# A change to a kernel

A Trainium2 kernel in Tile. Each change is traced through the code before it is run; then its result is given, and at the end why.

## The inputs

From the reference program:

~~~python
D_MODEL = 1024
BATCH = 1
SEQ = 1024
DEPTH = 2
CTX_LEN = 256
GRID_W = 64
ROPE_BASE = 10000.0
NORM_EPS = 1e-6
NEG_INF = -1e30
A_HEADS = 8
A_KV_HEADS = 2
A_HEAD_DIM = 64
A_WIDTH = A_HEADS * A_HEAD_DIM
A_KV_WIDTH = A_KV_HEADS * A_HEAD_DIM
WINDOW = 128
A_BLOCK = 128
B_GROUPS = 8
B_WIDTH = D_MODEL // 2
B_GROUP_DIM = B_WIDTH // B_GROUPS
CHUNK = 128
EVEN_MIX = A_WIDTH + B_WIDTH
EVEN_SPLITS = [A_WIDTH, A_WIDTH + A_KV_WIDTH, A_WIDTH + 2 * A_KV_WIDTH,
               A_WIDTH + 2 * A_KV_WIDTH + B_WIDTH, A_WIDTH + 2 * A_KV_WIDTH + 2 * B_WIDTH]
EVEN_IN = A_WIDTH + 2 * A_KV_WIDTH + 2 * B_WIDTH + EVEN_MIX
C_HEADS = 16
C_NOPE = 64
C_ROPE = 32
C_V = 64
Q_RANK = 256
KV_RANK = 128
C_WIDTH = C_HEADS * C_V
ODD_SPLITS = [Q_RANK, Q_RANK + KV_RANK, Q_RANK + KV_RANK + C_ROPE]
ODD_IN = Q_RANK + KV_RANK + C_ROPE + C_WIDTH
Q_BLOCK = 128
N_EVEN = (DEPTH + 1) // 2
N_ODD = DEPTH // 2
kernel_name = 'hybrid_dit_window_gmlp_mla'
_drawn_inputs = setup_inputs
def setup_inputs(seed: int = 0) -> dict:
    key = jax.random.key(seed)
    ks = jax.random.split(key, 24)
    f32 = jnp.float32
    def nrm(k, shape, s=1.0):
        return jax.random.normal(k, shape, f32) * s
    def w(k, shape, fan_in, g=1.0):
        return nrm(k, shape, g * fan_in ** -0.5)
    def gain(k, shape):
        return 1.0 + nrm(k, shape, 0.05)
    return {
        'x': nrm(ks[0], (BATCH, SEQ, D_MODEL)),
        'c': nrm(ks[1], (BATCH, D_MODEL)),
        'ctx': nrm(ks[2], (BATCH, CTX_LEN, D_MODEL)),
        'c_ctx': nrm(ks[3], (D_MODEL,)),
        'norm_g': gain(ks[4], (DEPTH, D_MODEL)),
        'w_ada': w(ks[5], (DEPTH, D_MODEL, 3 * D_MODEL), D_MODEL, 0.5),
        'b_ada': nrm(ks[6], (DEPTH, 3 * D_MODEL), 0.02),
        'w_in0': w(ks[7], (N_EVEN, D_MODEL, EVEN_IN), D_MODEL),
        'sink0': nrm(ks[8], (N_EVEN, A_HEADS), 0.5),
        'gm_ln_g': gain(ks[9], (N_EVEN, B_WIDTH)),
        'gm_ln_b': nrm(ks[10], (N_EVEN, B_WIDTH), 0.02),
        'gm_ws': w(ks[11], (N_EVEN, B_GROUPS, CHUNK, CHUNK), CHUNK),
        'gm_bs': 1.0 + nrm(ks[12], (N_EVEN, B_GROUPS, CHUNK), 0.02),
        'w_out0': w(ks[13], (N_EVEN, EVEN_MIX, D_MODEL), EVEN_MIX),
        'w_in1': w(ks[14], (N_ODD, D_MODEL, ODD_IN), D_MODEL),
        'q_norm': gain(ks[15], (N_ODD, Q_RANK)),
        'w_qb': w(ks[16], (N_ODD, Q_RANK, C_HEADS * (C_NOPE + C_ROPE)), Q_RANK),
        'kv_norm': gain(ks[17], (N_ODD, KV_RANK)),
        'w_kvb': w(ks[18], (N_ODD, KV_RANK, C_HEADS * (C_NOPE + C_V)), KV_RANK),
        'w_out1': w(ks[19], (N_ODD, C_WIDTH, D_MODEL), C_WIDTH),
        'final_g': gain(ks[20], (D_MODEL,)),
    }
def setup_inputs(seed=0):
    import zlib
    import numpy as np
    out = dict(_drawn_inputs(seed))
    spreads = {}
    factors = {'ctx': 6.076,
     'norm_g': 4.853,
     'b_ada': 4.366,
     'sink0': 8.0,
     'gm_ln_g': 8.0,
     'gm_ln_b': 8.0,
     'gm_bs': 8.0,
     'q_norm': 8.0,
     'w_qb': 3.225,
     'kv_norm': 8.0}
    for name, (base, spread) in spreads.items():
        noise = np.random.default_rng([zlib.crc32(name.encode()), seed]).standard_normal(out[name].shape)
        drawn = base * np.exp(spread * noise) if base else spread * noise
        out[name] = __import__('jax').numpy.asarray(drawn.astype(out[name].dtype))
    for name, factor in factors.items():
        out[name] = (out[name] * factor).astype(out[name].dtype)
    return out
~~~

## The kernel

This version passes the check below. Parts that the changes do not touch are left out, as marked.

~~~python
from contextlib import ExitStack
import concourse.bass as bass
import concourse.tile as tile
from concourse import mybir
from concourse.masks import make_identity
F32 = mybir.dt.float32
F32R = mybir.dt.float32r
BF16 = mybir.dt.bfloat16
AF = mybir.ActivationFunctionType
ALU = mybir.AluOpType
AX = mybir.AxisListType
PSUM = bass.MemoryType.PSUM
DRAM = bass.MemoryType.DRAM
P = 128
D = 1024
KC = D // P
TL = 1024
TC = 256
T = TL + TC
NT = T // P
NTL = TL // P
GROUPS = [(0, 512), (512, 512), (1024, 256)]
EPS = 1e-6
NEG = -1e30
PTS = 5
class Kernel:
    def __init__(self, tc, ins, out):
        self.tc = tc
        self.nc = tc.nc
        self.i = ins
        self.out = out
        self.n = 0
        self.loads = []
    def nm(self, s):
        self.n += 1
        return f"{s}_{self.n}"
    def pool(self, es, name, bufs=1, **kw):
        return es.enter_context(self.tc.tile_pool(name=name, bufs=bufs, **kw))
    def t(self, pool, shape, dt, tag, bufs=None):
        kw = {} if bufs is None else {"bufs": bufs}
        return pool.tile(shape, dt, tag=tag, name=self.nm(tag), **kw)
    def wide(self):
        return self.t(self.ps, [P, 1024], F32, "s", bufs=2)
    def bank(self):
        return self.t(self.ps, [P, 512], F32, "b", bufs=self.banks)
    def open_psum(self):
        self.es_ps = ExitStack()
        self.ps = self.pool(self.es_ps, "ps", space=PSUM)
        self.banks = 4
    def hi(self, eng, hi, src):
        nc = self.nc
        if eng == "A":
            nc.scalar.copy(hi, src)
        elif eng == "V":
            nc.vector.tensor_copy(hi, src)
        else:
            nc.gpsimd.tensor_copy(hi, src)
    def lo(self, eng, lo, src, hi):
        e = self.nc.vector if eng == "V" else self.nc.gpsimd
        e.tensor_tensor(lo, src, hi.bitcast(F32), op=ALU.subtract)
    def mm3(self, out, ah, al, bh, bl, start, stop):
        mm = self.nc.tensor.matmul
        mm(out, lhsT=ah, rhs=bh, start=start, stop=False)
        mm(out, lhsT=ah, rhs=bl, start=False, stop=False)
        mm(out, lhsT=al, rhs=bh, start=False, stop=stop)
    def rstd(self, v, n):
        nc = self.nc
        r = self.t(self.small, [P, n], F32, "rs_r", bufs=4)
        w = self.t(self.small, [P, n], F32, "rs_w", bufs=4)
        nc.gpsimd.tensor_tensor(r, v, self.mhalf[:, 0:n], op=ALU.pow)
        nc.vector.tensor_tensor(w, r, r, op=ALU.mult)
        nc.vector.tensor_tensor(w, w, v, op=ALU.mult)
        nc.vector.tensor_scalar(w, w, -0.5, 1.5, op0=ALU.mult, op1=ALU.add)
        nc.vector.tensor_tensor(r, r, w, op=ALU.mult)
        return r
    def rms(self, ss, n, width):
        v = self.t(self.small, [P, n], F32, "rs_v", bufs=4)
        self.nc.vector.tensor_scalar(v, ss, 1.0 / width, EPS, op0=ALU.mult, op1=ALU.add)
        return self.rstd(v, n)
    def load(self, out, src):
        ins = self.nc.sync.dma_start(out, src)
        for prev in self.loads[-2:]:
            self.tc.add_manual_dep(ins.ins, prev.name,
                                   mybir.DependencyInfo(mybir.DependencyClass.NoSync, mybir.DependencyReason.DATA),
                                   reason="load order")
        self.loads.append(ins.ins)
        return ins
    def raw(self, src, shape, load=None):
        r = self.t(self.rawp, [P, D], F32, "raw", bufs=2)
        n = 1
        for s in shape[1:]:
            n *= s
        v = r[:, 0:n]
        if len(shape) == 3:
            v = v.rearrange("p (a b) -> p a b", a=shape[1])
        (load or self.nc.sync.dma_start)(v, src)
        return v
    def wblock(self, pool, src, kc=KC, eng=("A", "G"), load=None):
        raw = self.raw(src, [P, kc, P], load)
        step = min(4, kc)
        out = []
        for k in range(0, kc, step):
            h = self.t(pool, [P, step, P], F32R, "w_hi", bufs=4)
            l = self.t(pool, [P, step, P], F32R, "w_lo", bufs=4)
            self.hi(eng[0], h, raw[:, k:k + step])
            self.lo(eng[1], l, raw[:, k:k + step], h)
            out += [(h[:, j], l[:, j]) for j in range(step)]
        return out
    def project(self, w, xh, xl, g0, gn):
        ps = self.bank()[:, 0:gn]
        for _ in self.project_steps(ps, w, xh, xl, g0, gn, len(w)):
            pass
        return ps
    def project_steps(self, ps, w, xh, xl, g0, gn, step):
        for k, (wh, wl) in enumerate(w):
            self.mm3(ps, wh, wl, xh[:, k, g0:g0 + gn], xl[:, k, g0:g0 + gn], k == 0, k == len(w) - 1)
            if k % step == step - 1 and k < len(w) - 1:
                yield
    def silu2(self, out, ps):
        nc = self.nc
        nc.scalar.activation(out, ps, AF.Tanh, scale=0.5)
        nc.vector.scalar_tensor_tensor(out, out, 1.0, ps, op0=ALU.add, op1=ALU.mult)
    def run(self):
        nc = self.nc
        with ExitStack() as es:
            self.cp = cp = self.pool(es, "const")
            self.open_psum()
            dr = self.pool(es, "dram", space=DRAM)
            self.small = self.pool(es, "small", bufs=2)
            self.rawp = self.pool(es, "raws")
            self.ident = cp.tile([P, P], F32, name="ident")
            make_identity(nc, self.ident)
            self.ones = cp.tile([P, 64], F32, name="ones")
            nc.vector.memset(self.ones, 1.0)
            self.identb = cp.tile([P, P], BF16, name="identb")
            nc.vector.tensor_copy(self.identb, self.ident)
            self.mhalf = cp.tile([P, 16], F32, name="mhalf")
            nc.vector.memset(self.mhalf, -0.5)
            self.m_prev = cp.tile([P, P], BF16, name="m_prev")
            self.m_next = cp.tile([P, P], BF16, name="m_next")
            for m, s in ((self.m_prev, 1), (self.m_next, -1)):
                nc.gpsimd.memset(m, 0.0)
                nc.gpsimd.affine_select(m, m, pattern=[[s, P]], compare_op=ALU.is_ge, fill=NEG,
                                        base=0, channel_multiplier=-s)
            self.q_d = dr.tile([512, T], F32, name="q_d")
            self.u_d = dr.tile([512, T], F32, name="u_d")
            self.y_d = dr.tile([D, T], F32, name="y_d")
            self.c_d = dr.tile([D, TL], F32, name="c_d")
            self.x1_d = dr.tile([TL, D], F32, name="x1_d")
            self.g1_d = dr.tile([D, TL], F32, name="g1_d")
            self.pe_d = dr.tile([512, TL], F32, name="pe_d")
            self.s_d = dr.tile([8, 2, TL], F32, name="s_d")
            self.r_d = dr.tile([8, 2, TL], F32, name="r_d")
            self.gate_d = dr.tile([4, 2, 512], F32, name="gate_d")
            self.aT = [cp.tile([P, 2, KC], F32, name=f"aT{l}") for l in range(2)]
            self.sT = [cp.tile([P, 2, KC], F32, name=f"sT{l}") for l in range(2)]
            self.layer0_in()
            self.layer0_out()
            self.layer1_in()
            self.layer1_attention()
            self.layer1_out()
            self.es_ps.close()
    def ada_setup(self, load):
        nc, i, cp = self.nc, self.i, self.cp
        cc = cp.tile([P, KC, 2], F32, name="cc")
        load(cc, i["ccT"])
        self.ng = cp.tile([P, 2, KC], F32, name="ng")
        load(self.ng, i["ngT"])
        self.bt = self.wap.tile([P, 3, 512], F32, name="bt", bufs=1)
        nc.gpsimd.memset(self.bt, 0.0)
        self.cs = cp.tile([P, KC, 32], F32, name="cs")
        nc.vector.memset(self.cs, 0.0)
        th = cp.tile([P, KC, 2], F32, name="cth")
        nc.scalar.activation(th, cc, AF.Tanh, scale=0.5)
        nc.vector.tensor_scalar(th, th, 0.5, 0.5, op0=ALU.mult, op1=ALU.add)
        nc.vector.tensor_tensor(self.cs[:, :, 0:2], th, cc, op=ALU.mult)
    def ada_step(self, bank, k, ps, load=None):
        nc, i = self.nc, self.i
        for h in range(2):
            wa = self.t(self.wap, [P, D], F32, "wa")
            layer, c0 = (bank, h * D) if bank < 2 else (h, 2 * D)
            (load or nc.sync.dma_start)(wa, i["w_ada"][layer, k * P:(k + 1) * P, c0:c0 + D])
            for g in (2 * h, 2 * h + 1):
                nc.tensor.matmul(ps[32 * g:32 * g + 32, 0:512], lhsT=self.cs[:, k, :],
                                 rhs=wa[:, (g % 2) * 512:(g % 2 + 1) * 512], start=k == 0, stop=k == KC - 1)
    def ada_end(self, bank, ps):
# ... lines 187 to 198 left out
        for r in range(2):
# ... lines 200 to 203 left out
            nc.vector.tensor_copy(v(self.sT[bank][:, r]), w(0))
    def gate_tile(self, pool, layer, r):
        g = self.t(pool, [P, 2, 512], F32, "gate_bc", bufs=1)
        for h in range(2):
            self.nc.sync.dma_start(g[:, h], self.gate_d[2 * layer + h, r].partition_broadcast(P))
        return g
    def layer0_in(self):
        nc, i = self.nc, self.i
        es_h = ExitStack()
        hp = self.pool(es_h, "hT0")
        hh = hp.tile([P, KC, T], F32R, name="h0h")
        hl = hp.tile([P, KC, T], F32R, name="h0l")
# ... lines 216 to 220 left out
        self.vt = kp.tile([P, NT, P], F32, name="vt")
        self.kk = [[kp.tile([P, T], F32R, name=f"k{a}{b}") for a in "hl"] for b in range(2)]
# ... lines 223 to 226 left out
        def load(g0, gn):
            xs = []
            for j in range(gn // P):
                x = self.t(xp, [P, D], F32, "x", bufs=5)
                load_(x, i["xs"][g0 + j * P:g0 + (j + 1) * P, :])
                xs.append(x)
            return xs
        def norm(xs):
            n = len(xs)
            ss = self.t(self.small, [P, 4], F32, "ss")
            for j, x in enumerate(xs):
                junk = self.t(xp, [P, D], BF16, "junk", bufs=1)
                nc.scalar.activation(junk, x, AF.Square, accum_out=ss[:, j:j + 1])
            r = self.rms(ss[:, 0:n], n, D)
            for j in range(n):
                nc.vector.tensor_scalar_mul(xs[j], xs[j], r[:, j:j + 1])
        def flip(xs, c, tp):
            for j, x in enumerate(xs):
                nc.tensor.transpose(tp[:, j * P:(j + 1) * P], x[:, c * P:(c + 1) * P], self.ident)
            return tp
        def modulate(g0, gn, c, tp):
            rr = 0 if g0 < TL else 1
            hf = self.t(xp, [P, 512], F32, "hf", bufs=3)
            nc.scalar.activation(hf[:, :gn], tp[:, :gn], AF.Identity,
                                 bias=self.sT[0][:, rr, c:c + 1], scale=self.aT[0][:, rr, c:c + 1])
            self.hi("V", hh[:, c, g0:g0 + gn], hf[:, :gn])
            self.lo("V" if c % 2 else "G", hl[:, c, g0:g0 + gn], hf[:, :gn], hh[:, c, g0:g0 + gn])
# ... lines 254 to 281 left out
        ca = rp.tile([P, TL], F32, name="ca", bufs=1)
        sa = rp.tile([P, TL], F32, name="sa", bufs=1)
# ... lines 284 to 287 left out
        def qk(w, dst, g0, gn):
            ps = self.project(w, hh, hl, g0, gn)
            d = dst[:, g0:g0 + gn]
            nc.scalar.copy(d, ps)
            if g0 < TL:
                sh = self.t(xp, [P, 512], F32, "hf", bufs=3)
                nc.vector.stream_shuffle(sh, d, swap)
                nc.gpsimd.tensor_tensor(d, d, ca[:, g0:g0 + gn], op=ALU.mult)
                nc.vector.tensor_tensor(sh, sh, sa[:, g0:g0 + gn], op=ALU.mult)
                nc.vector.tensor_tensor(d, d, sh, op=ALU.add)
        ada = [(b, k) for b in (1, 2) for k in range(KC)]
        def ada_steps(n):
            for _ in range(n):
                if not ada:
                    return
                b, k = ada.pop(0)
                if k == 0:
                    self.ada_ps = self.bank()
                self.ada_step(b, k, self.ada_ps)
                if k == KC - 1:
                    self.ada_end(b, self.ada_ps)
# ... lines 309 to 338 left out
        sg = bp.tile([P, 4, T], F32, name="sg")
        es_m = ExitStack()
        mp = self.pool(es_m, "mp", bufs=2, side="right")
        vwh = mp.tile([P, KC, 640], F32R, name="vwh", bufs=1)
        vwl = mp.tile([P, KC, 640], F32R, name="vwl", bufs=1)
        wsT = mp.tile([P, 8, P], F32, name="wsT", bufs=1)
        lng = mp.tile([P, 512], F32, name="lng", bufs=1)
        lnb = mp.tile([P, 512], F32, name="lnb", bufs=1)
        bsb = mp.tile([P, 4, P], F32, name="bsb", bufs=1)
# ... lines 348 to 361 left out
        def spatial(t, z):
            tp = self.bank()
            for g in range(8):
                o = tp[64 * (g % 2):64 * (g % 2) + 64, (g // 2) * P:(g // 2 + 1) * P]
                nc.tensor.matmul(o, lhsT=z[:, g * 64:(g + 1) * 64], rhs=wsT[:, g], start=True, stop=True)
            tv = tp.rearrange("p (a b) -> p a b", a=4)
            nc.vector.tensor_tensor(tv, tv, bsb, op=ALU.add)
            u = sg[:, :, t * P:(t + 1) * P]
            nc.vector.tensor_tensor(u, u, tv, op=ALU.mult)
            nc.sync.dma_start(self.u_d[:, t * P:(t + 1) * P].rearrange("(a p) c -> p a c", p=P), u)
# ... lines 372 to 405 left out
        self.ya = {}
        def gate(j, kind):
            if kind == "a":
                w = wa0 if j == 0 else self.wblock(wp, i["w0"][13 + j])
# ... lines 410 to 429 left out
        for _ in gate(0, "a"):
# ... lines 431 to 434 left out
        for n, _ in enumerate(self.attention0(ap)):
# ... lines 436 to 442 left out
    def load_wo(self):
        self.es_wo = ExitStack()
        wop = self.pool(self.es_wo, "wo")
        self.woh = wop.tile([P, KC, D], F32R, name="woh")
        self.wol = wop.tile([P, KC, D], F32R, name="wol")
        for k in range(KC):
            raw = self.raw(self.i["w_out0"][k * P:(k + 1) * P, :], [P, D])
            self.hi("A", self.woh[:, k], raw)
            self.lo("G", self.wol[:, k], raw, self.woh[:, k])
    def attention0(self, ap):
        nc, i = self.nc, self.i
        scale = 64 ** -0.5
        nsink = ap.tile([P, 8], F32, name="nsink", bufs=1)
        nc.sync.dma_start(nsink, i["sink"].partition_broadcast(P))
        sink = ap.tile([P, 8], F32, name="sink", bufs=1)
        nc.vector.tensor_copy(sink, nsink)
        nc.vector.tensor_scalar_mul(nsink, nsink, -1.0)
        def queries(hp):
            qf = self.t(ap, [P, T], F32, "qf", bufs=1)
            nc.sync.dma_start(qf, self.q_d[hp * P:(hp + 1) * P, :])
            out = []
            for e in range(2):
                r, o = slice(64 * e, 64 * e + 64), slice(64 - 64 * e, 128 - 64 * e)
                qs = self.t(ap, [P, T], F32R, "qs", bufs=3)
                self.hi("A", qs[r], qf[r])
                self.lo("V", qs[o], qf[r], qs[r])
                out.append(qs)
            return out
# ... lines 471 to 503 left out
        def back(p, tiles):
            n = len(tiles)
            pt = self.t(ap, [P, 5, P], F32, "pt")
            for a in range(0, n, 4):
                m = min(4, n - a)
                tp = self.bank()
                for j in range(m):
                    nc.tensor.transpose(tp[:, j * P:(j + 1) * P], p[:, (a + j) * P:(a + j + 1) * P], self.ident)
                e = nc.scalar.copy if a == 0 else nc.vector.tensor_copy
                e(pt[:, a:a + m], tp[:, 0:m * P].rearrange("p (a b) -> p a b", a=m))
            return pt
        def av(hp, qt, pts, tiles, acc):
            o = (qt % 2) * P
            for j, kt in enumerate(tiles):
                for e in range(2):
                    nc.tensor.matmul(acc[64 * e:64 * e + 64, o:o + P],
                                     lhsT=self.vt[:, kt, (hp // 2) * 64:(hp // 2) * 64 + 64],
                                     rhs=pts[e][:, j], start=j == 0, stop=j == len(tiles) - 1)
            if qt % 2:
                cols = slice((qt - 1) * P, (qt + 1) * P)
                y = self.ya[hp][:, cols]
                nc.vector.scalar_tensor_tensor(y, acc[:, 0:2 * P], 0.5, y, op0=ALU.mult, op1=ALU.mult)
                nc.sync.dma_start(self.y_d[hp * P:(hp + 1) * P, cols], y)
        pend, pts, accs = [], {}, {}
        def finish(u):
            hp, qt, e, p, tiles = u
            pts[e] = back(p, tiles)
            if e == 1:
                if qt % 2 == 0:
                    accs[0] = self.bank()
                av(hp, qt, pts, tiles, accs[0])
        qn = queries(0)
        for hp in range(4):
# ... lines 537 to 548 left out
    def layer0_out(self):
        nc, i = self.nc, self.i
        es = ExitStack()
# ... lines 552 to 597 left out
        for t in range(NT):
            cur = (t, *front(t))
            if t == 0:
# ... lines 601 to 603 left out
                self.h1h = hp.tile([P, KC, T], F32R, name="h1h")
                self.h1l = hp.tile([P, KC, T], F32R, name="h1l")
# ... lines 606 to 611 left out
    def layer1_in(self):
# ... lines 613 to 615 left out
        self.qnh = lp.tile([P, 2, TL], F32R, name="qnh")
        self.qnl = lp.tile([P, 2, TL], F32R, name="qnl")
        self.kvh = lp.tile([P, T], F32R, name="kvh")
        self.kvl = lp.tile([P, T], F32R, name="kvl")
        self.pk = lp.tile([P, T], F32, name="pk")
        qn = lp.tile([P, 2], F32, name="qn")
        kn = lp.tile([P, 1], F32, name="kn")
# ... lines 623 to 625 left out
        cct = rp.tile([P, TL], F32, name="cct", bufs=1)
        sct = rp.tile([P, TL], F32, name="sct", bufs=1)
        def gates(js):
            for j in js:
                w = self.wblock(gp, i["w1g"][j])
                for g0, gn in GROUPS[:2]:
                    ps = self.project(w, self.h1h, self.h1l, g0, gn)
                    gg = self.t(gp, [P, 512], F32, "gg")
                    self.silu2(gg, ps)
                    nc.sync.dma_start(self.g1_d[j * P:(j + 1) * P, g0:g0 + gn], gg)
        gates([0, 1])
        es = ExitStack()
        ip = self.pool(es, "in1", bufs=2)
        wh = ip.tile([P, KC, 416], F32R, name="w1h", bufs=1)
        wl = ip.tile([P, KC, 416], F32R, name="w1l", bufs=1)
# ... lines 641 to 678 left out
        for g0, gn in GROUPS:
            toks = []
            c0 = 0 if g0 < TL else 160
            for j in range(gn // P):
# ... lines 683 to 692 left out
                if g0 < TL:
                    nc.scalar.activation(junk, tok[:, 0:256], AF.Square, accum_out=ss[:, 0:1])
                    nc.vector.tensor_scalar(v[:, 0:1], ss[:, 0:1], 1.0 / 256, EPS, op0=ALU.mult, op1=ALU.add)
                else:
                    nc.vector.memset(v[:, 0:1], 1.0)
                nc.scalar.activation(junk[:, 0:P], tok[:, 256:384], AF.Square, accum_out=ss[:, 1:2])
                nc.vector.tensor_scalar(v[:, 1:2], ss[:, 1:2], 1.0 / 128, EPS, op0=ALU.mult, op1=ALU.add)
                r = self.rstd(v, 2)
                if g0 < TL:
                    nc.vector.tensor_scalar_mul(tok[:, 0:256], tok[:, 0:256], r[:, 0:1])
                nc.vector.tensor_scalar_mul(tok[:, 256:384], tok[:, 256:384], r[:, 1:2])
                toks.append(tok)
            if prev:
                transposes(*prev)
            prev = (g0, gn, toks)
        gates([2])
        transposes(*prev)
        es.close()
        def rope(g):
            w = self.wblock(gp, i["wq_p"][g], kc=2, eng=("V", "G"))
# ... lines 713 to 723 left out
        for j in range(4):
            if j < 2:
                gates([3 + j])
            rope(j)
        es_r.close()
        self.open_attention1()
        gates([5])
        self.prep_first()
        gates(range(6, 8))
        self.es_h1.close()
    def open_attention1(self):
        nc = self.nc
        self.es_c1 = ExitStack()
        k1 = self.pool(self.es_c1, "c1keep")
        self.kring = [[(k1.tile([P, T], F32R, name=f"kh0{e}"), k1.tile([P, T], F32R, name=f"kl0{e}"))
                       for e in range(2)]]
        self.vpool = [k1]
        self.es_c1t = ExitStack()
        self.c1 = self.pool(self.es_c1t, "c1temp", bufs=2)
        self.qpool = [self.c1]
        self.kpe(0)
    def kpe(self, par):
        for kh, kl in self.kring[par]:
            self.hi("A", kh[64:96], self.pk[64:96])
            self.lo("V", kl[64:96], self.pk[64:96], kh[64:96])
    def prep_first(self):
        self.v4, self.wq, self.pq = {}, {}, {}
        for p in (self.prep_v(0), self.prep_pair(0), self.prep_q(0, 0)):
            for _ in p:
                pass
    QG = 256
    def prep_v(self, g):
        nc, i, c1 = self.nc, self.i, self.c1
        yield
        cols = slice(g * 256, (g + 1) * 256)
        raw = self.raw(i["wkv_v"][:, cols], [P, 256])
        wvh = self.t(c1, [P, 256], F32R, "wvh", bufs=1)
        wvl = self.t(c1, [P, 256], F32R, "wvl", bufs=1)
        self.hi("A", wvh, raw)
        self.lo("V", wvl, raw, wvh)
        yield
        for a in range(0, NT, 2):
            tp = self.bank()
            for b in range(2):
                kt = slice((a + b) * P, (a + b + 1) * P)
                self.mm3(tp[:, b * 256:(b + 1) * 256], self.kvh[:, kt], self.kvl[:, kt], wvh, wvl, True, True)
            yield
            if a == 0:
                v4 = self.t(self.vpool[g % 2], [P, NT, 256], F32, "v4", bufs=1)
                self.v4[g] = v4
            nc.scalar.copy(v4[:, a:a + 2], tp.rearrange("p (a b) -> p a b", a=2))
            yield
    def prep_pair(self, hp):
        nc, i, c1 = self.nc, self.i, self.c1
        yield
        w = self.wblock(c1, i["wkv_k"][:, hp * P:(hp + 1) * P].unsqueeze(1), kc=1, eng=("V", "G"))
        self.wq[hp] = self.wblock(c1, i["wq_n"][hp], kc=2, eng=("V", "G"))
        yield
        ring = self.kring[hp % 2]
        kvh, kvl = self.kvh.unsqueeze(1), self.kvl.unsqueeze(1)
        for g0, gn in GROUPS:
            ps = self.project(w, kvh, kvl, g0, gn)
            yield
            c = slice(g0, g0 + gn)
            src = [ps[64 * e:64 * e + 64] for e in range(2)]
            for e in range(2):
                nc.scalar.copy(ring[e][0][0:64, c], src[e])
            for e in range(2):
                nc.vector.tensor_tensor(ring[e][1][0:64, c], src[e], ring[e][0][0:64, c].bitcast(F32), op=ALU.subtract)
            yield
    def prep_q(self, hp, qg):
        nc = self.nc
        pool = self.qpool[qg % len(self.qpool)]
        cols = slice(qg * self.QG, (qg + 1) * self.QG)
        pe = self.t(self.c1, [P, 2, self.QG], F32, "pe", bufs=2)
        nc.sync.dma_start(pe[64:96], self.pe_d[64 * hp:64 * hp + 64, cols].rearrange("(e p) c -> p e c", e=2))
        tp = self.bank()
        w = self.wq[hp]
        for k in range(2):
            self.mm3(tp[:, 0:self.QG], *w[k], self.qnh[:, k, cols], self.qnl[:, k, cols], k == 0, k == 1)
        yield
        qh = self.t(pool, [P, 2, self.QG], F32R, "qh", bufs=1)
        ql = self.t(pool, [P, 2, self.QG], F32R, "ql", bufs=1)
        src = [tp[64 * e:64 * e + 64, 0:self.QG] for e in range(2)]
        for e in range(2):
            nc.scalar.copy(qh[0:64, e], src[e])
        for e in range(2):
            nc.vector.tensor_tensor(ql[0:64, e], src[e], qh[0:64, e].bitcast(F32), op=ALU.subtract)
        self.hi("A", qh[64:96], pe[64:96])
        self.lo("G", ql[64:96], pe[64:96], qh[64:96])
        self.pq[(hp, qg)] = [(qh[:, e], ql[:, e]) for e in range(2)]
        yield
    def layer1_attention(self):
        nc, i = self.nc, self.i
        scale = 96 ** -0.5
        QG = self.QG
        self.es_c2 = ExitStack()
        self.k2 = k2 = self.pool(self.es_c2, "c2keep", side="right")
        self.kring.append([(k2.tile([P, T], F32R, name=f"kh1{e}"), k2.tile([P, T], F32R, name=f"kl1{e}"))
                           for e in range(2)])
        self.vpool.append(k2)
        es = ExitStack()
        c2 = self.pool(es, "c2temp", bufs=2, side="right")
        self.qpool.append(c2)
        self.kpe(1)
        self.es_ps.close()
        self.es_ps = ExitStack()
        self.ps = self.pool(self.es_ps, "psC", space=PSUM)
        self.banks = 2
        units = [(hp, qg, e) for hp in range(8) for qg in range(TL // QG) for e in range(2)]
        N = len(units)
        cur, pts, accs, folds = {}, {}, {}, {}
        def scores(n, a):
            hp, qg, e = units[n]
            (qh, ql), (kh, kl) = self.pq[(hp, qg)][e], self.kring[hp % 2][e]
            if a == 0:
                pts[n] = self.t(k2, [P, NT, QG], F32, "pt", bufs=PTS)
            s = self.t(self.ps, [P, 512], F32, "s", bufs=4)
            for b in range(2):
                c = slice((a + b) * P, (a + b + 1) * P)
                self.mm3(s[:, b * QG:(b + 1) * QG], kh[0:96, c], kl[0:96, c], qh[0:96], ql[0:96], True, True)
            nc.scalar.copy(pts[n][:, a:a + 2], s.rearrange("p (a b) -> p a b", a=2))
        def maxima(n, a):
            v = pts[n][:, a:a + 2]
            if a == 2:
                cur[n] = self.t(c2, [P, 2, QG], F32, "mx", bufs=2)
                nc.vector.tensor_tensor(cur[n], v, pts[n][:, 0:2], op=ALU.max)
            else:
                nc.vector.tensor_tensor(cur[n], v, cur[n], op=ALU.max)
            if a == NT - 2:
                nc.vector.tensor_tensor(cur[n][:, 0], cur[n][:, 0], cur[n][:, 1], op=ALU.max)
        def maximum(n):
            mx = cur[n]
            tp = self.t(self.ps, [P, 512], F32, "tm", bufs=1)
            for j in range(2):
                nc.tensor.transpose(tp[:, j * P:(j + 1) * P], mx[:, 0, j * P:(j + 1) * P], self.ident)
            st = self.t(c2, [P, 2], F32, "stC", bufs=2)
            nc.vector.reduce_max(st, tp[:, 0:QG].rearrange("p (a b) -> p a b", a=2), axis=AX.X)
            cur[n] = (tp, st)
        def spread(n):
            tp, st = cur[n]
            for j in range(2):
                nc.tensor.transpose(tp[:, QG + j * P:QG + (j + 1) * P], st[:, j:j + 1].broadcast_to([P, P]), self.ident)
            cur[n] = mb = self.t(c2, [P, QG], F32, "mb", bufs=2)
            nc.scalar.copy(mb, tp[:, QG:2 * QG])
        def shift(n, a):
            mv = cur[n].unsqueeze(1).broadcast_to([P, 2, QG])
            v = pts[n][:, a:a + 2]
            (nc.vector if a in SHIFT_V else nc.gpsimd).tensor_tensor(v, v, mv, op=ALU.subtract)
        def exponent(n, a, b):
            nc.scalar.activation(pts[n][:, a:b], pts[n][:, a:b], AF.Exp, scale=scale)
        def fold(n, eng):
            pt = pts[n]
            if eng == "V":
                folds[n, 0] = g = self.t(c2, [P, 2, QG], F32, "half", bufs=1)
                nc.vector.tensor_tensor(g, pt[:, 0:2], pt[:, 2:4], op=ALU.add)
                return
            folds[n] = f = self.t(c2, [P, 2, QG], F32, "fold", bufs=3)
            nc.gpsimd.tensor_tensor(f, pt[:, 6:8], pt[:, 8:10], op=ALU.add)
            nc.gpsimd.tensor_tensor(f, f, pt[:, 4:6], op=ALU.add)
            nc.gpsimd.tensor_tensor(f, f, folds.pop((n, 0)), op=ALU.add)
        def av(m, k0, k1):
            hp, qg, _ = units[2 * m]
            if k0 == 0:
                accs[m] = self.t(self.ps, [P, 512], F32, "acc", bufs=1)
            for kt in range(k0, k1):
                for e in range(2):
                    vc = ((2 * hp + e) % 4) * 64
                    nc.tensor.matmul(accs[m][64 * e:64 * e + 64, 0:QG], lhsT=self.v4[hp // 2][:, kt, vc:vc + 64],
                                     rhs=pts[2 * m + e][:, kt], start=kt == 0, stop=kt == NT - 1)
        def sums(m):
            for j in range(2):
                for e in range(2):
                    nc.tensor.matmul(accs[m][64 * e:64 * e + 64, QG:2 * QG], lhsT=self.ones, rhs=folds[2 * m + e][:, j],
                                     start=j == 0, stop=j == 1)
        def gated(m):
            hp, qg, _ = units[2 * m]
            acc = accs.pop(m)
            rows, cols = slice(hp * P, (hp + 1) * P), slice(qg * QG, (qg + 1) * QG)
            gt = self.t(c2, [P, QG], F32, "gt", bufs=2)
            nc.sync.dma_start(gt, self.g1_d[rows, cols])
            sm = self.t(c2, [P, QG], F32, "sm", bufs=1)
            nc.scalar.copy(sm, acc[:, QG:2 * QG])
            nc.sync.dma_start(self.s_d[hp, :, cols], sm[0:P:64])
            nc.vector.scalar_tensor_tensor(gt, acc[:, 0:QG], 0.5, gt, op0=ALU.mult, op1=ALU.mult)
            nc.sync.dma_start(self.c_d[rows, cols], gt)
        def invert(hp):
            v = self.t(c2, [P, 16], F32, "rec", bufs=2)
            flat = lambda d: d[hp].rearrange("e (p c) -> (e p) c", c=16)
            nc.sync.dma_start(v, flat(self.s_d))
            yield
            yield
            nc.vector.reciprocal(v, v)
            nc.sync.dma_start(flat(self.r_d), v)
        K, V = (0, 1, 3, 5, 8, 9, 11, 13), (0, 2, 4, 6, 8, 10)
        def plan(n):
            s, hp = n % 16, n // 8
            if s == 0:
                self.values = self.prep_v(hp // 2 + 1) if hp < 6 else iter(())
            if s % 8 == 0 and hp < 7:
                self.pairs = self.prep_pair(hp + 1)
            out = []
            if s % 8 == 6:
                if hp < 7:
                    out.append(self.prep_q(hp + 1, 0))
            elif s % 2 == 0:
                out.append(self.prep_q(hp, s % 8 // 2 + 1))
            if s in K and hp < 7:
                out.append(self.pairs)
            if s in V:
                out.append(self.values)
            return out
        SHIFT_V = (6, 8, 4)
        preps, inv = [], iter(())
        E = mybir.EngineType
        with self.tc.manual_schedule(engines={E.PE, E.Activation, E.DVE, E.Pool}):
            for n in range(N + 5):
                m = (n - 3) // 2
                odd = n % 2
                work = 0 <= m < N // 2
                new, old = n < N, 1 <= n <= N
                if new:
                    scores(n, 0)
                    scores(n, 2)
                if old:
                    maximum(n - 1)
                if new:
                    maxima(n, 2)
                if odd and m > 0:
                    sums(m - 1)
                for p in preps:
                    next(p, None)
                if odd and m > 0:
                    gated(m - 1)
                    if m % 4 == 0:
                        inv = invert(m // 4 - 1)
                    next(inv, None)
                if new:
                    scores(n, 4)
                    scores(n, 6)
                if old:
                    spread(n - 1)
                    for a in (6, 8, 4, 2, 0):
                        shift(n - 1, a)
                if new:
                    scores(n, 8)
# ... lines 970 to 974 left out
                    exponent(n - 1, 0, 4)
                if 2 <= n <= N + 1:
                    fold(n - 2, "V")
                    fold(n - 2, "G")
                preps = plan(n) if new else []
                for p in preps:
                    next(p, None)
                if work:
                    av(m, *((0, 5) if odd else (5, NT)))
                if n in (N - 5, N - 4, N - 3):
                    self.load_wo1(n - N + 5, n - N + 6)
            for _ in inv:
                pass
        self.es_ps.close()
        self.open_psum()
        es.close()
        self.es_c1t.close()
        self.load_wo1(3, 8)
    def load_wo1(self, k0, k1):
        if k0 == 0:
            self.wo1 = []
        ring = [t for r in self.kring for t in r]
        for k in range(k0, k1):
            if k in (0, 1):
                h, l = ring[k]
            elif k in (3, 4):
                h, l = ring[k - 1]
            else:
                pool, tag, bufs = (self.vpool[0], "v4", 1) if k == 2 else (self.k2, "pt", PTS)
                w = self.t(pool, [P, 2, D], F32R, tag, bufs=bufs)
                h, l = w[:, 0], w[:, 1]
            h, l = h[:, 0:D], l[:, 0:D]
            raw = self.raw(self.i["w_out1"][k * P:(k + 1) * P, :], [P, D])
            self.hi("A", h, raw)
            self.lo("G" if k < 3 else "V", l, raw, h)
            self.wo1.append((h, l))
    def layer1_out(self):
        nc, i = self.nc, self.i
        es = ExitStack()
        op = self.pool(es, "out1", bufs=2)
        gate = self.gate_tile(op, 1, 0)
        fg = op.tile([P, D], F32, name="fg", bufs=1)
        nc.sync.dma_start(fg, i["final_g"].partition_broadcast(P))
        for t in range(NTL):
            yf = self.t(op, [P, KC, P], F32, "yf")
            nc.sync.dma_start(yf, self.c_d[:, t * P:(t + 1) * P].rearrange("(k p) c -> p k c", p=P))
            rt = self.t(op, [P, KC, P], F32, "rt", bufs=1)
            for e in range(2):
                nc.sync.dma_start(rt[64 * e:64 * e + 64],
                                  self.r_d[:, e, t * P:(t + 1) * P].partition_broadcast(64))
            nc.vector.tensor_tensor(yf, yf, rt, op=ALU.mult)
            yh = self.t(op, [P, KC, P], F32R, "yh")
            yl = self.t(op, [P, KC, P], F32R, "yl")
            self.hi("A", yh, yf)
            self.lo("V", yl, yf, yh)
            x = self.t(op, [P, D], F32, "x", bufs=2)
            nc.sync.dma_start(x, self.x1_d[t * P:(t + 1) * P, :])
            ps = self.wide()
            ss = self.t(self.small, [P, 2], F32, "ss1")
            for h in range(2):
                cols = slice(h * 512, (h + 1) * 512)
                for k, (wh, wl) in enumerate(self.wo1):
                    self.mm3(ps[:, cols], yh[:, k], yl[:, k], wh[:, cols], wl[:, cols], k == 0, k == KC - 1)
                nc.vector.tensor_tensor(ps[:, cols], ps[:, cols], gate[:, h], op=ALU.mult)
                nc.vector.tensor_tensor(x[:, cols], x[:, cols], ps[:, cols], op=ALU.add)
                nc.scalar.activation(ps[:, cols], x[:, cols], AF.Square, accum_out=ss[:, h:h + 1])
            nc.vector.tensor_tensor(ss[:, 0:1], ss[:, 0:1], ss[:, 1:2], op=ALU.add)
            r = self.rms(ss[:, 0:1], 1, D)
            o = self.t(op, [P, D], F32, "o", bufs=2)
            nc.vector.scalar_tensor_tensor(o, x, r[:, 0:1], fg, op0=ALU.mult, op1=ALU.mult)
            nc.sync.dma_start(self.out[t * P:(t + 1) * P, :], o)
        es.close()
        self.es_c2.close()
        self.es_c1.close()
        self.es_l1.close()
def _layout(inputs):
    import numpy as np
    g = {k: np.asarray(v) for k, v in inputs.items()}
    a = {}
    a["xs"] = np.concatenate([g["x"][0], g["ctx"][0]], axis=0)
    col = lambda v: v.reshape(KC, P).T
    a["ccT"] = np.stack([col(g["c"][0]), col(g["c_ctx"])], axis=-1)
    a["ngT"] = np.stack([col(g["norm_g"][0]), col(g["norm_g"][1])], axis=1)
    b = g["b_ada"].reshape(2, 6, 512)
    banks = [[b[0, j] for j in range(4)], [b[1, j] for j in range(4)], [b[0, 4], b[0, 5], b[1, 4], b[1, 5]]]
    a["bada"] = np.stack([np.stack([np.stack([rows[j] for rows in banks])] * 2) for j in range(4)])
    a["w_ada"] = g["w_ada"]
    w = g["w_in0"][0]
    starts = ([768 + 128 * j for j in range(4)] + [1792 + 512 + 128 * j for j in range(4)] + [512]
              + [128 * j for j in range(4)] + [1792 + 128 * j for j in range(4)])
    blk = lambda m, s, kc: m[:, s:s + P].reshape(kc, P, P).transpose(1, 0, 2)
    a["w0"] = np.stack([blk(w, s, KC) for s in starts])
    a["wv"] = np.concatenate([w[:, 640:768], w[:, 1280:1792]], axis=1).reshape(KC, P, 640)
    a["wsT"] = g["gm_ws"][0].transpose(2, 0, 1)
    a["ln_g"] = g["gm_ln_g"][0]
    a["ln_b"] = g["gm_ln_b"][0]
    a["bs"] = g["gm_bs"][0].reshape(4, 2, P).transpose(1, 0, 2)
    a["sink"] = g["sink0"][0]
    a["w_out0"] = g["w_out0"][0]
    w = g["w_in1"][0]
    a["w1a"] = w[:, 0:416]
    a["w1g"] = np.stack([blk(w, 416 + 128 * j, KC) for j in range(8)])
    a["qnT"] = g["q_norm"][0].reshape(2, P).T
    a["kvnT"] = g["kv_norm"][0].reshape(1, P).T
    w = g["w_qb"][0].reshape(256, 16, 96)
    wn = w[:, :, 0:64].reshape(256, 1024)
    wp = w[:, :, 64:96].reshape(256, 512)
    a["wq_n"] = np.stack([blk(wn, 128 * j, 2) for j in range(8)])
    a["wq_p"] = np.stack([blk(wp, 128 * j, 2) for j in range(4)])
    w = g["w_kvb"][0].reshape(128, 16, 128)
    a["wkv_k"] = w[:, :, 0:64].reshape(128, 1024)
    a["wkv_v"] = w[:, :, 64:128].reshape(128, 1024)
    a["w_out1"] = g["w_out1"][0]
    a["final_g"] = g["final_g"]
    tok = np.arange(TL)
    pos = np.stack([tok // 64, tok % 64]).astype(np.float32)
    for names, hd in ((("ca", "sa"), 64), (("cc", "sc"), 32)):
        half = hd // 4
        dim = np.arange(P) % hd
        inv = (10000.0 ** (-np.arange(half, dtype=np.float32) / np.float32(half))).astype(np.float32)
        ang = pos[dim // (2 * half)] * inv[dim % half][:, None]
        sign = np.where(dim % (2 * half) < half, -1.0, 1.0).astype(np.float32)[:, None]
        a[names[0]] = np.cos(ang).astype(np.float32)
        a[names[1]] = (np.sin(ang) * sign).astype(np.float32)
    return {k: np.ascontiguousarray(v, dtype=np.float32) for k, v in a.items()}
def kernel(**inputs):
# ... lines 1101 to 1105 left out
    for name, a in _layout(inputs).items():
        arrays[f"in_{name}_dram"] = a
        ins[name] = nc.dram_tensor(f"in_{name}_dram", a.shape, mybir.dt.from_np(a.dtype), kind="ExternalInput").ap()
    out = nc.dram_tensor("out_0_dram", (TL, D), F32, kind="ExternalOutput").ap()
    with tile.TileContext(nc, schedule_with_timeline_sim=True) as tc:
        Kernel(tc, ins, out).run()
    r = run_bass_kernel_spmd(nc, [arrays], core_ids=[0])
    return r.results[0]["out_0_dram"].reshape(1, TL, D)
~~~

## The check

Each version is built for the chip and then run in the instruction-level simulator with its race detector on. The run must end, and the outputs must be finite and agree with the reference within bounds. A version can fail by a data race, a semaphore race, a deadlock, NaN or inf, wrong values, a read of memory that it has not written, or a refusal by the build. The simulator fills memory that was never written with NaN and refuses most reads of bytes that still belong to an earlier tile. Tile gives a tile its slot at its first write; tiles of one tag take their slots in the order in which the code first writes them, while other ready work may be reordered; a deadlock over slots is found when the kernel is built.

## Change 1, to the kernel above

~~~diff
--- before.py
+++ after.py
@@ -822,6 +822,8 @@
         self.kring.append([(k2.tile([P, T], F32R, name=f"kh1{e}"), k2.tile([P, T], F32R, name=f"kl1{e}"))
                            for e in range(2)])
         self.vpool.append(k2)
+        self.wo1 = {}
+        self.o1 = self.pool(self.es_c2, "o1", side="right")
         es = ExitStack()
         c2 = self.pool(es, "c2temp", bufs=2, side="right")
         self.qpool.append(c2)
@@ -907,14 +909,16 @@
             nc.sync.dma_start(self.s_d[hp, :, cols], sm[0:P:64])
             nc.vector.scalar_tensor_tensor(gt, acc[:, 0:QG], 0.5, gt, op0=ALU.mult, op1=ALU.mult)
             nc.sync.dma_start(self.c_d[rows, cols], gt)
-        def invert(hp):
-            v = self.t(c2, [P, 16], F32, "rec", bufs=2)
-            flat = lambda d: d[hp].rearrange("e (p c) -> (e p) c", c=16)
-            nc.sync.dma_start(v, flat(self.s_d))
-            yield
+        def invert(hp, c0, c1):
+            n = (c1 - c0) // 64
+            v = self.t(c2, [P, 16], F32, "rec", bufs=2)[:, 0:n]
+            flat = lambda d: d[hp, :, c0:c1].rearrange("e (p c) -> e p c", c=n)
+            for e in range(2):
+                nc.sync.dma_start(v[64 * e:64 * e + 64], flat(self.s_d)[e])
             yield
             nc.vector.reciprocal(v, v)
-            nc.sync.dma_start(flat(self.r_d), v)
+            for e in range(2):
+                nc.sync.dma_start(flat(self.r_d)[e], v[64 * e:64 * e + 64])
         K, V = (0, 1, 3, 5, 8, 9, 11, 13), (0, 2, 4, 6, 8, 10)
         def plan(n):
             s, hp = n % 16, n // 8
@@ -955,9 +959,11 @@
                     next(p, None)
                 if odd and m > 0:
                     gated(m - 1)
+                    next(inv, None)
                     if m % 4 == 0:
-                        inv = invert(m // 4 - 1)
-                    next(inv, None)
+                        inv = invert(m // 4 - 1, 0, TL) if m < N // 2 else invert(7, 768, TL)
+                    elif m > 28:
+                        inv = invert(7, (m - 29) * 256, (m - 28) * 256)
                 if new:
                     scores(n, 4)
                     scores(n, 6)
@@ -981,40 +987,46 @@
                     next(p, None)
                 if work:
                     av(m, *((0, 5) if odd else (5, NT)))
-                if n in (N - 5, N - 4, N - 3):
-                    self.load_wo1(n - N + 5, n - N + 6)
+                if n == N - 3:
+                    self.es_c1t.close()
+                    self.es_wx = ExitStack()
+                    self.wxp = self.pool(self.es_wx, "wx")
+                if N - 6 <= n < N + 2:
+                    self.load_wo1((0, 1, 2, 5, 6, 7, 3, 4)[n - N + 6])
+                if n == N:
+                    self.out_start()
             for _ in inv:
                 pass
         self.es_ps.close()
         self.open_psum()
         es.close()
-        self.es_c1t.close()
-        self.load_wo1(3, 8)
-    def load_wo1(self, k0, k1):
-        if k0 == 0:
-            self.wo1 = []
+    def load_wo1(self, k):
         ring = [t for r in self.kring for t in r]
-        for k in range(k0, k1):
-            if k in (0, 1):
-                h, l = ring[k]
-            elif k in (3, 4):
-                h, l = ring[k - 1]
-            else:
-                pool, tag, bufs = (self.vpool[0], "v4", 1) if k == 2 else (self.k2, "pt", PTS)
-                w = self.t(pool, [P, 2, D], F32R, tag, bufs=bufs)
-                h, l = w[:, 0], w[:, 1]
-            h, l = h[:, 0:D], l[:, 0:D]
-            raw = self.raw(self.i["w_out1"][k * P:(k + 1) * P, :], [P, D])
-            self.hi("A", h, raw)
-            self.lo("G" if k < 3 else "V", l, raw, h)
-            self.wo1.append((h, l))
+        if k in (0, 1):
+            h, l = ring[k]
+        elif k in (3, 4):
+            h, l = ring[k - 1]
+        else:
+            pool, tag, bufs = ((self.vpool[0], "v4", 1) if k == 2 else (self.k2, "pt", PTS) if k == 7
+                               else (self.wxp, "wx", 2))
+            w = self.t(pool, [P, 2, D], F32R, tag, bufs=bufs)
+            h, l = w[:, 0], w[:, 1]
+        h, l = h[:, 0:D], l[:, 0:D]
+        raw = self.raw(self.i["w_out1"][k * P:(k + 1) * P, :], [P, D])
+        self.hi("A", h, raw)
+        self.lo("G" if k in (0, 1, 2) else "V", l, raw, h)
+        self.wo1[k] = (h, l)
+    def out_start(self):
+        nc = self.nc
+        self.gate1 = self.gate_tile(self.o1, 1, 0)
+        self.fg = self.t(self.o1, [P, D], F32, "fg")
+        nc.sync.dma_start(self.fg, self.i["final_g"].partition_broadcast(P))
     def layer1_out(self):
         nc, i = self.nc, self.i
         es = ExitStack()
         op = self.pool(es, "out1", bufs=2)
-        gate = self.gate_tile(op, 1, 0)
-        fg = op.tile([P, D], F32, name="fg", bufs=1)
-        nc.sync.dma_start(fg, i["final_g"].partition_broadcast(P))
+        ORDER = (0, 1, 2, 5, 6, 7, 3, 4)
+        gate, fg = self.gate1, self.fg
         for t in range(NTL):
             yf = self.t(op, [P, KC, P], F32, "yf")
             nc.sync.dma_start(yf, self.c_d[:, t * P:(t + 1) * P].rearrange("(k p) c -> p k c", p=P))
@@ -1033,8 +1045,9 @@
             ss = self.t(self.small, [P, 2], F32, "ss1")
             for h in range(2):
                 cols = slice(h * 512, (h + 1) * 512)
-                for k, (wh, wl) in enumerate(self.wo1):
-                    self.mm3(ps[:, cols], yh[:, k], yl[:, k], wh[:, cols], wl[:, cols], k == 0, k == KC - 1)
+                for n, k in enumerate(ORDER):
+                    wh, wl = self.wo1[k]
+                    self.mm3(ps[:, cols], yh[:, k], yl[:, k], wh[:, cols], wl[:, cols], n == 0, n == KC - 1)
                 nc.vector.tensor_tensor(ps[:, cols], ps[:, cols], gate[:, h], op=ALU.mult)
                 nc.vector.tensor_tensor(x[:, cols], x[:, cols], ps[:, cols], op=ALU.add)
                 nc.scalar.activation(ps[:, cols], x[:, cols], AF.Square, accum_out=ss[:, h:h + 1])
@@ -1045,6 +1058,7 @@
             nc.sync.dma_start(self.out[t * P:(t + 1) * P, :], o)
         es.close()
         self.es_c2.close()
+        self.es_wx.close()
         self.es_c1.close()
         self.es_l1.close()
 def _layout(inputs):
~~~

### Trace

1. The diff, hunk by hunk.
- Attention setup: `self.wo1` becomes a dict; pool `o1` opens on the right inside `es_c2`, above `k2` and below `c2temp`.
- `invert(hp, c0, c1)`: part ranges of `s_d`/`r_d`, two DMAs each way, one `yield` instead of two.
- Call site: `next(inv, None)` moves ahead of the assignment; new calls for hp 7.
- Loop tail: at n == 61 `es_c1t` closes and pool `wx` opens; weights load one per trip; `out_start()` at n == 64. The late `es_c1t.close()` and `load_wo1(3, 8)` go.
- `load_wo1(k)`: k 5 and 6 go to `wx`, k 7 to `pt`, k 2 to `v4`.
- `layer1_out`: gate and `fg` come from `o1`; `ORDER` sets the accumulation order; `es_wx.close()` is added.

2. Could `wo1` be short or misplaced? N = 64. `if N - 6 <= n < N + 2` covers n = 58..65, indices 0..7 of `(0, 1, 2, 5, 6, 7, 3, 4)`. All eight keys are written, and `ORDER` reads each once with start at n == 0 and stop at n == 7. Weight k meets `yh[:, k]`, so the sum is the same product set.

3. Are the targets free at those trips?
- k 0 and 1 at n = 58, 59 take `kring[0][0]` and `kring[0][1]`, last read by `scores` of hp 6 at n = 55.
- k 2 at n = 60 takes the second use of `v4` in `vpool[0]` after g = 2 (hp 4 and 5), whose `av` ended near n = 50.
- k 7 at n = 63 is written after `pts[63]`, so it takes unit 59's slot. Units 58 and 59 are m = 29, with `av` at n = 61 and 62. That is before n = 63.
- k 3 and 4 at n = 64, 65 take `kring[1]`, whose last `scores` are n = 62 (e = 0) and n = 63 (e = 1).
No slot cycle appears here.

4. Is `c1temp` still written after its close at n = 61? `plan(60)` has s = 12 and makes `prep_q(7, 3)`; its second half runs at n = 61, before the close, and its `qh` comes from `c2` because 3 % 2 = 1. `prep_q(7, 2)` put its `qh` in `c1`, read by `scores` at n = 60 and 61, both ahead of the close. `plan(62)` has s % 8 == 6 with hp 7 and adds nothing. No later tile is requested from `c1`.

5. The pool stacks. On the left, `wx` replaces `c1temp` above `c1keep`, and `out1` opens above `wx`. At the end `es`, `es_c2`, `es_wx`, `es_c1`, `es_l1` close; the left order is out1, wx, c1keep. On the right, `c2temp` closes first, then `o1` and `k2`. Nesting is kept.

6. Does SBUF hold all this during attention? Bytes per partition: the layer-1 tiles qnh, qnl, kvh, kvl, pk give 16384 + 10240 + 5120 = 31744. `raws` is 8192. `c1keep` is 20480 + 10240 = 30720. `k2` is 20480 + 10240 + 5 × 10240 = 81920. `c1temp` is 8192 (w_hi, w_lo) + 2048 + 4096 + 4096 = 18432. `c2temp` is near 21.7 KB. With about 3.6 KB of constants and small tiles that is about 196 KB, and `o1` adds 8192, making about 204.5 KB. The Trainium skill gives 224 KiB less 16 KiB of DMA scratch, about 212992 bytes, so this phase fits.

7. And in `layer1_out`? `es_c1t` is closed in both versions there, and `es_l1`, `es_c1`, `es_c2` stay open until the end.
- Before: 31744 + 8192 + 30720 + 81920 = 152576. `out1` held yf 8192, rt 4096, yh 8192, yl 8192, x 8192, o 8192, gate 4096, fg 4096 = 53248. Sum 205824, with constants (ident 512, ones 256, identb 256, two masks 512, cs 1024, and small ones) and `small` about 209.5 KB. It fits with about 3 KB to spare.
- After: `out1` drops gate and fg to 45056; `o1` holds those 8192; `wx` holds 2 × [P, 2, 1024] fp32r = 16384. Sum 152576 + 45056 + 8192 + 16384 = 222208, about 225.9 KB with constants.
That exceeds the limit of about 208 KiB by about 12.9 KB. Nothing shrank in exchange: `pt` keeps `bufs=PTS` = 5 although only k = 7 uses it now. `wx` stays open because `es_wx.close()` follows `es.close()` of `out1`. The lines that name the layer-1 pool are left out, but `kvh` and the others are `lp` tiles and the only matching late close is `es_l1`. Without those 31744 bytes it would fit, but no printed line closes them earlier. The finding is an overflow at the build, when `out1` is placed.

8. Does the new `invert` finish its work? At n = 59 (m = 28), `inv = invert(6, 0, TL)` is created and not started. At n = 61 (m = 29), `next(inv, None)` runs its loads up to the single `yield`; then `elif m > 28` replaces it with `invert(7, 0, 256)`. The reciprocal and the store for hp 6 are dropped. At n = 63 and 65 the same happens to columns 0:256 and 256:512 of hp 7. At n = 67 (m = 32) `next` starts `invert(7, 512, 768)`, which is replaced by `invert(7, 768, TL)`; only that last one is drained by `for _ in inv`.
Earlier heads survive: hp 0 is created at m = 4, loads at m = 5, stores at m = 6. So `r_d[6]` whole and `r_d[7, :, 0:768]` have no writer on the printed lines. Lines 970 to 974 are left out; they sit in the maxima and exponent part, and nothing printed suggests a further `next(inv)`.

9. What would that do? `layer1_out` reads `self.r_d[:, e, t * P:(t + 1) * P]` for every head, so t = 0 would read DRAM never written, filled with NaN. It would be met only if the build succeeds.

10. Operands of `invert`: n = 4 for 256 columns, 16 for 1024. `v[64 * e:64 * e + 64]` is 64 partitions by n, and `"e (p c) -> e p c"` gives p = 64. The load and store use the same map, so shapes agree. `fold`, `sums` and the PSUM banks are unchanged.

11. `out_start` at n = 64 writes `gate1` and `fg` by DMA before `layer1_out` reads them; `gate_d` was filled in layer 0, whose details in `ada_end` are left out. This closes.

12. Weighing: two faults stand. The SBUF total of step 7 is met at the build on every schedule, if the 208 KiB budget holds. The lost reciprocals of step 8 would follow in the simulator as a read of unwritten `r_d`. The build comes first, so the forecast is a refusal for lack of space, with the unwritten read as the alternative.

Verdict before the run: the build refuses it (chance of passing: 4 in 100).

### Result

The version was refused by the build.

~~~text
ValueError: Not enough space for pool "out1" with 44 kb per partition, max_allocated=0 in MemoryType.SB. There was 30.96875 kb per partition left
  Pool allocated at kernel.py:38
  line 1125, in kernel: Kernel(tc, ins, out).run()
  line 125, in run: with ExitStack() as es:
~~~

## Trying a fix

Step 7: `out1` asks 44 kb, its 45056 bytes; 30.96875 kb remain, 13.03125 too few. `wx` holds 16 kb while `pt` slots stand idle, so k 5 and 6 belong there, after `pts[63]`. Step 8's dropped `invert` stores need finishing too.

~~~diff
--- before.py
+++ after.py
@@ -965,4 +965,5 @@
                     elif m > 28:
                         inv = invert(7, (m - 29) * 256, (m - 28) * 256)
+                    next(inv, None)
                 if new:
                     scores(n, 4)
@@ -988,10 +989,6 @@
                 if work:
                     av(m, *((0, 5) if odd else (5, NT)))
-                if n == N - 3:
-                    self.es_c1t.close()
-                    self.es_wx = ExitStack()
-                    self.wxp = self.pool(self.es_wx, "wx")
-                if N - 6 <= n < N + 2:
-                    self.load_wo1((0, 1, 2, 5, 6, 7, 3, 4)[n - N + 6])
+                if N - 5 <= n < N + 3:
+                    self.load_wo1(n - N + 5)
                 if n == N:
                     self.out_start()
@@ -1001,4 +998,5 @@
         self.open_psum()
         es.close()
+        self.es_c1t.close()
     def load_wo1(self, k):
         ring = [t for r in self.kring for t in r]
@@ -1008,6 +1006,5 @@
             h, l = ring[k - 1]
         else:
-            pool, tag, bufs = ((self.vpool[0], "v4", 1) if k == 2 else (self.k2, "pt", PTS) if k == 7
-                               else (self.wxp, "wx", 2))
+            pool, tag, bufs = (self.vpool[0], "v4", 1) if k == 2 else (self.k2, "pt", PTS)
             w = self.t(pool, [P, 2, D], F32R, tag, bufs=bufs)
             h, l = w[:, 0], w[:, 1]
@@ -1026,5 +1023,5 @@
         es = ExitStack()
         op = self.pool(es, "out1", bufs=2)
-        ORDER = (0, 1, 2, 5, 6, 7, 3, 4)
+        ORDER = tuple(range(KC))
         gate, fg = self.gate1, self.fg
         for t in range(NTL):
@@ -1059,5 +1056,4 @@
         es.close()
         self.es_c2.close()
-        self.es_wx.close()
         self.es_c1.close()
         self.es_l1.close()
~~~

Without `wx`, 46.96875 kb should remain for 44. Weights 3 and 4 load at n = 62 and 63, after their rings' last `scores`; 5 to 7 follow at n = 64 to 66, into slots of units 59 to 61, whose `av` ends by n = 64. The added `next` starts each `invert` at once, so the following odd trip stores it before replacement. The left-out lines and the new DMA forms remain risks. Chance of passing: 85 in 100.

The patched version passed the check.

The pass bears out the space count: with `wx` gone `out1` is placed, so the patch cures the fault. The added `next(inv, None)` was not tested alone; lines 970 to 974 are left out, so the dropped stores remain likely. Given up are the early `c1temp` close and the earlier loads of weights 0 to 2, by one trip, and of weights 5 to 7, by three; weights 3 and 4 load two trips sooner than in change 1. Single-buffering four of `out1`'s 8 KiB tags would also free 16 KiB. The patched version was not run on a chip.

## Why change 1 failed

A pool takes room for all its slots until its stack closes, and a new pool must fit beside every one still open. That full count is inferred from the sizes, which agree with it. Before the change weights 5, 6 and 7 reused `pt` slots and no `wx` existed, so `out1`, then 52 KiB, fitted with about 2.97 KiB spare.

On the printed lines a second rule applies: a generator replaced while it stands at a `yield` never runs its remaining statements. Before the change the heads' `invert` generators were created four odd trips apart, enough for two yields and the store.

On a chip. The build refuses this version, so no program exists and nothing reaches a chip.

The trace in hindsight. The forecast was right, and step 7 decided it: its excess of about 12.9 KB is near the 13344 bytes that follow from the message's two figures. Its claim that the layer-1 tiles stay open rested on left-out lines, and the message bears it out.

Step 3 is false in "the second use of `v4` in `vpool[0]`": g = 0 and g = 2 both use it, so weight 2 is the third.

Step 8's dropped reciprocals recount correctly on the printed lines but were never run, since the build stopped first. The patched version lets each `invert` finish, so its pass does not show what the loss would have done.

To carry over. When a change opens a pool that outlives its phase, add up in bytes every pool still open where the next one is allocated, including a tag kept at full `bufs` for a single remaining tile.
